# A change to a kernel

A Trainium2 kernel in Tile. Each change is traced through the code before it is run; then its result is given, and at the end why.

## The inputs

From the reference program:

~~~python
D_MODEL = 1024
BATCH = 1
SEQ = 256
DEPTH = 2
CHUNK = 64
Q_BLOCK = 128
SSD_HEADS = 16
SSD_HEAD_DIM = 64
SSD_INNER = SSD_HEADS * SSD_HEAD_DIM
SSD_GROUPS = 2
SSD_STATE = 128
SSD_CONV = 4
SSD_CONV_DIM = SSD_INNER + 2 * SSD_GROUPS * SSD_STATE
SB_HEADS = 8
SB_HEAD_DIM = 64
SB_WIDTH = SB_HEADS * SB_HEAD_DIM
MLA_HEADS = 8
MLA_Q_RANK = 256
MLA_KV_RANK = 128
MLA_NOPE = 64
MLA_ROPE = 32
MLA_V = 64
ROPE_THETA = 10000.0
FOX_HEADS = 8
FOX_HEAD_DIM = 64
FOX_WIDTH = FOX_HEADS * FOX_HEAD_DIM
EVEN_IN = SSD_INNER + SSD_CONV_DIM + SSD_HEADS + 3 * SB_WIDTH
EVEN_OUT = SSD_INNER + SB_WIDTH
ODD_IN = MLA_Q_RANK + MLA_KV_RANK + MLA_ROPE + 3 * FOX_WIDTH + FOX_HEADS
ODD_OUT = MLA_HEADS * MLA_V + FOX_WIDTH
MOE_GROUPS = 4
MOE_EXPERTS_PER_GROUP = 4
MOE_EXPERTS = MOE_GROUPS * MOE_EXPERTS_PER_GROUP
MOE_TOP_K = 2
MOE_FF = 256
DEEPNORM_ALPHA = (2.0 * DEPTH) ** 0.25
DEEPNORM_BETA = (8.0 * DEPTH) ** -0.25
LN_EPS = 1e-5
RMS_EPS = 1e-6
N_EVEN = (DEPTH + 1) // 2
def setup_inputs(seed=0):
    out = dict(first_inputs(seed))
    for name, value in second_inputs(seed + 1).items():
        if name != "x":
            out[name + "_2"] = value
    return out
def setup_inputs(seed=0):
    import zlib
    import numpy as np
    out = dict(_drawn_inputs(seed))
    spreads = {}
    factors = {'ev_d_skip': 6.202,
     'ev_norm_g': 2.96,
     'od_q_norm_g': 8.0,
     'od_kv_norm_g': 8.0,
     'moe_b_group': 8.0,
     'moe_b_expert': 4.306,
     'l1_da_q_norm_2': 3.183,
     'l1_da_k_norm_2': 3.714,
     'l1_da_lambda_q1_2': 2.964,
     'l1_da_lambda_q2_2': 3.185,
     'l1_da_subln_2': 3.279,
     'l1_moe_norm_2': 3.969}
    for name, (base, spread) in spreads.items():
        noise = np.random.default_rng([zlib.crc32(name.encode()), seed]).standard_normal(out[name].shape)
        drawn = base * np.exp(spread * noise) if base else spread * noise
        out[name] = __import__('jax').numpy.asarray(drawn.astype(out[name].dtype))
    for name, factor in factors.items():
        out[name] = (out[name] * factor).astype(out[name].dtype)
    return out
~~~

## The kernel

This version passes the check below. Parts that the changes do not touch are left out, as marked.

~~~python
import math
from contextlib import ExitStack, contextmanager, nullcontext
import numpy as np
import concourse.bass as bass
import concourse.tile as tile
from concourse import mybir
from concourse.bass import ds
from concourse._compat import with_exitstack
F32 = mybir.dt.float32
F32R = mybir.dt.float32r
BF = mybir.dt.bfloat16
I32 = mybir.dt.int32
AF = mybir.ActivationFunctionType
OP = mybir.AluOpType
AX = mybir.AxisListType
P = 128
D = 1024
S = 256
ALPHA = 4.0 ** 0.25
NEG = -1e30
CAP1 = 64
CAP2 = 128
SMALL = 5
SEQ = (0, 5, 1, 2, 6, 3, 4, 7)
LAMBDA_INIT = 0.8 - 0.6 * math.exp(-0.3)
WBUFS = dict(raw=5, wx=7)
PBUFS = dict(acc=3, tp=2, ms=2, av=1)
SPLIT = 2
AHEAD = 100
FA, FB = 0, 4
W1, WG, W2 = 20, 0, 16
FC, FD = 4, 7
DTC = 3
W0, FH = 8, 2
WP, WQ = 0, 2
H1, H2 = 0, 1
MID = 0
HB = 2
W3 = 8
XL = 1
PRE = "t4/t2/t1/t0"
ORDER = "ACDF"
BUFS = {
    "even": dict(t8=3, t4=7, t2=6, t1=2, t0=2, tz=16),
    "odd": dict(t8=4, t4=5, t2=5, t1=2, t0=6, tz=16),
    "moe1": dict(t8=3, t4=3, t2=5, t1=3, t0=4, tz=16, hz=4, beside=1),
    "sg": dict(t8=6, t4=2, t2=4, t1=1, t0=3, tz=8),
    "ffn": dict(t8=7, t4=0, t2=4, t1=1, t0=1, tz=16),
    "diff": dict(t8=0, t4=7, t2=8, t1=4, t0=8, tz=24, hd=8, acc=3, av=1),
    "moe2": dict(t8=1, t4=0, t2=5, t1=3, t0=4, tz=16, hh=7, hl=7, more=2, beside=1),
}
def two_pi_pieces():
    rest, pieces = 2.0 * math.pi, []
    for _ in range(3):
        e = math.floor(math.log2(rest))
        q = 2.0 ** (e - 7)
        piece = math.floor(rest / q) * q
        pieces.append(piece)
        rest -= piece
    pieces.append(float(np.float32(rest)))
    return pieces
class Fused:
    def __init__(self, ctx, tc, A):
        self.tc, self.nc, self.A = tc, tc.nc, A
        self.cp = ctx.enter_context(tc.tile_pool(name="consts", bufs=1))
        self.xp = ctx.enter_context(tc.tile_pool(name="xs", bufs=2))
        self.pp = ctx.enter_context(tc.tile_pool(name="psum", bufs=1, space=bass.MemoryType.PSUM))
        self.wp = ctx.enter_context(tc.tile_pool(name="weights", bufs=1))
        self.hp = ctx.enter_context(tc.tile_pool(name="inputs", bufs=1))
# ... lines 70 to 76 left out
    def phase(self, name):
        self.bufs = {**WBUFS, **PBUFS, **BUFS[name]}
        with self.tc.tile_pool(name=self.name(name), bufs=1, reuse_waits="tile") as self.ap:
            for tag in PRE.split("/") if PRE and name == "moe1" else ():
                self.T([P, {"t0": 128, "t1": 256, "t2": 512, "t4": 1024, "tz": 32}[tag]], tag=tag)
            yield
    def X(self):
        return self.xp.tile([P, 2, D], F32, name=self.name("x"), tag="x")
    def name(self, s="t"):
        self.n += 1
        return f"{s}_{self.n}"
    def T(self, shape, dtype=F32, tag=None, name=None):
        size = int(np.prod(shape[1:])) * (2 if dtype == BF else 4)
        if tag is None:
            tag = next(t for t, b in (("tz", 128), ("t0", 512), ("t1", 1024), ("t2", 2048), ("t4", 4096), ("t8", 8192)) if size <= b)
        return self.ap.tile(shape, dtype, name=self.name(tag), tag=tag, bufs=self.bufs[tag])
    def HL(self, shape, dtype=F32R):
        return self.hp.tile(shape, dtype, name=self.name("hl"), tag="hl", bufs=2)
    def PS(self, shape, tag, dtype=F32):
        return self.pp.tile(shape, dtype, name=self.name(tag), tag=tag, bufs=PBUFS[tag])
    def C(self, shape, dtype=F32):
        n = self.name("c")
        return self.cp.tile(shape, dtype, name=n, tag=n)
    def selector(self, h):
        return self.picks[:, h:h + 1].to_broadcast([96, P])
    def rows(self, src, n, width):
        nc = self.nc
        out, rest = self.T([96, width], BF), self.T([n, width])
        nc.vector.memset(out, 0.0)
        nc.vector.tensor_copy(out[0:n], src)
        self.tt(rest, src, out[0:n], OP.subtract)
        nc.vector.tensor_copy(out[32:32 + n], rest)
        self.tt(rest, rest, out[32:32 + n], OP.subtract)
        nc.vector.tensor_copy(out[64:64 + n], rest)
        return out
    def act(self, out, in_, func=AF.Copy, **kw):
        return self.nc.scalar.activation(out, in_, func, **kw)
    def tt(self, out, a, b, op):
        return self.nc.vector.tensor_tensor(out, a, b, op=op)
    def ts(self, out, a, s1, s2, op0, op1=None):
        if op1 is None:
            self.nc.vector.tensor_scalar(out, a, s1, s2, op0=op0)
        else:
            self.nc.vector.tensor_scalar(out, a, s1, s2, op0=op0, op1=op1)
    def stt(self, out, a, s, b, op0, op1, **kw):
        return self.nc.vector.scalar_tensor_tensor(out, a, s, b, op0=op0, op1=op1, **kw)
    def mm(self, out, lhsT, rhs, start, stop, **kw):
        return self.nc.tensor.matmul(out, lhsT, rhs, start=start, stop=stop, **kw)
    def mm3(self, out, h, l, wh, wl, start, stop):
        self.mm(out, h, wh, start, False)
        self.mm(out, h, wl, False, False)
        self.mm(out, l, wh, False, stop)
    def awake(self, ps, n):
        for _ in range(n):
            self.mm(ps, self.ident_bf, self.ident_bf[:, None, :].to_broadcast([P, 4, P]), True, True)
    def small_dma(self, out, in_):
        self.nc.gpsimd.dma_start(out, in_)
    def constants(self):
        nc, A = self.nc, self.A
        tmp = ExitStack()
        tp = tmp.enter_context(self.tc.tile_pool(name="setup", bufs=1))
        jp = tp.tile([P, P], I32, name="jp")
# ... lines 139 to 169 left out
        slots = tp.tile([P, P], F32, name="slots")
        ji = tp.tile([P, P], I32, name="ji")
# ... lines 172 to 175 left out
        self.before = {}
        for n in (4, 8):
            ij = tp.tile([P, n, n], I32, name=f"ij{n}")
# ... lines 179 to 186 left out
        nc, A = self.nc, self.A
        def row(ap, n):
            t = self.C([P, n])
            nc.sync.dma_start(t, ap.partition_broadcast(P))
            return t
# ... lines 192 to 202 left out
        rows, at = self.T([64, P]), 0
# ... lines 204 to 211 left out
        def turn():
            ps = self.PS([P, 64], "tp")
            self.nc.tensor.transpose(ps, rows, self.ident[0:64, 0:64])
            self.nc.vector.tensor_copy(cols, ps)
        return turn
    def gcol(self, n, k):
        i, c = self.col[n]
        return self.cols[i][:, c + k:c + k + 1]
    def halved(self, m, n):
        wx = self.wp.tile([P, 2, m, n], F32R, name=self.name("wx"), tag="wx", bufs=WBUFS["wx"])
        return wx[:, 0], wx[:, 1]
    def whole(self, *shape):
        more = self.bufs.get("more", 0)
        n, self.wholes = sum(WBUFS.values()) + more, self.wholes + 1
        if self.wholes % n < WBUFS["raw"]:
            tag = "raw"
        else:
            tag = "more" if self.wholes % n < WBUFS["raw"] + more else "wx"
        return self.piece("whole", [P, *shape], tag)
    def piece(self, name, shape, tag):
        if tag == "more":
            return self.ap.tile(shape, F32, name=self.name(name), tag=tag, bufs=self.bufs[tag])
        return self.wp.tile(shape, F32, name=self.name(name), tag=tag, bufs=WBUFS[tag])
    def slab(self, src, k, n):
        nc = self.nc
        self.raws += 1
        at = self.raws % (WBUFS["raw"] + self.bufs.get("more", 0))
        raw = self.piece("raw", [P, k, n], "raw" if at < WBUFS["raw"] else "more")
        nc.sync.dma_start(raw, src)
        m = k // SPLIT if k % SPLIT == 0 else k
        hs, ls = [], []
        for a in range(0, k, m):
            h, l = self.halved(m, n)
            hold = self.holds.pop(0) if self.holds else None
            with self.tc.issue_after(hold.ins) if hold else nullcontext():
                nc.scalar.copy(h, raw[:, a:a + m])
            fence = self.fences.pop(0) if self.fences else None
            with self.tc.issue_after(fence.ins) if fence else nullcontext():
                self.tt(l, raw[:, a:a + m], h.bitcast(F32), OP.subtract)
            hs += [h[:, i] for i in range(m)]
            ls += [l[:, i] for i in range(m)]
        return hs, ls
    def lone(self, src, k, n):
        raw = self.T([P, k, n], tag="t4")
        self.nc.sync.dma_start(raw, src)
        h, l = (self.T([P, k, n], F32R, tag="t4") for _ in range(2))
        self.split(h, l, raw)
        return [h[:, i] for i in range(k)], [l[:, i] for i in range(k)]
    def kslab(self, w, k0, nk, c0, n):
        return self.slab(w[k0 * P:(k0 + nk) * P, c0:c0 + n].rearrange("(k p) c -> p k c", p=P), nk, n)
    def split(self, h, l, src, scale=None):
        if scale is None:
            self.upper_part = self.nc.scalar.copy(h, src)
            return self.tt(l, src, h.bitcast(F32), OP.subtract)
        else:
            self.upper_part = self.act(h, src, AF.Copy, scale=scale)
            return self.stt(l, src, scale, h.bitcast(F32), OP.mult, OP.subtract)
    def transpose_split(self, x, nkb, gain=None, tag=None, early=False):
        if early:
            h, l = (self.HL([P, nkb, S]) for _ in range(2))
        else:
            h, l = (self.T([P, nkb, S], F32R, tag=tag) for _ in range(2))
        for t in range(2):
            with self.tc.high_priority(AHEAD) if t == 0 and early else nullcontext():
                self.transpose_tokens(x, t, h, l, nkb, gain)
        return h, l
    def transpose_tokens(self, x, t, h, l, nkb, gain):
        s = slice(t * P, (t + 1) * P)
        for k in range(0, nkb, 4):
            n = min(4, nkb - k)
            ps = self.PS([P, 4, P], "tp")
            for a in range(n):
                self.moved = self.nc.tensor.transpose(ps[:, a], x[:, t, (k + a) * P:(k + a + 1) * P], self.ident)
            if gain is None:
                self.turned = self.split(h[:, k:k + n, s], l[:, k:k + n, s], ps[:, 0:n])
            else:
                for a in range(n):
                    self.turned = self.split(h[:, k + a, s], l[:, k + a, s], ps[:, a], self.gcol(gain, 0 if gain == "subln" else k + a))
    def blocks(self, h, l):
        return [(h[:, k], l[:, k]) for k in range(h.shape[1])]
    def gemm_x(self, xs, w, c0, n, evac, tag="acc", late=0):
        pieces = [(hl[a:a + 4], k0 + a) for hl, k0 in xs for a in range(0, len(hl), 4)]
        ps = [self.PS([P, n], tag) for _ in range(2)]
        def part(t, i, wh, wl):
            hl = pieces[i][0]
            s = slice(t * P, (t + 1) * P)
            for k, (h, l) in enumerate(hl):
                self.mm3(ps[t], h[:, s], l[:, s], wh[k], wl[k], i == 0 and k == 0, i == len(pieces) - 1 and k == len(hl) - 1)
        held = []
        for i, (hl, k0) in enumerate(pieces):
            held.append((i, *self.kslab(w, k0, len(hl), c0, n)))
            if i < len(pieces) - late:
                for t in range(2):
                    part(t, *held[-1])
                held.pop()
        for t in range(2):
            for piece in held:
                part(t, *piece)
            evac(t, ps[t])
    def gemm_w(self, h, l, nkb, w, c0, n, evac, tag="acc"):
        wh, wl = self.kslab(w, 0, nkb, c0, n)
        ps = self.PS([P, n // P, S], tag)
        for b in range(n // P):
            for k in range(nkb):
                s = slice(b * P, (b + 1) * P)
                self.mm(ps[:, b], wh[k][:, s], h[:, k], k == 0, False)
                self.mm(ps[:, b], wl[k][:, s], h[:, k], False, False)
                self.mm(ps[:, b], wh[k][:, s], l[:, k], False, k == nkb - 1)
        evac(ps)
    def rstd(self, var, eps, scale, n=2):
        v = self.T([P, n])
        self.ts(v, var, scale, eps, OP.mult, OP.add)
        r = self.T([P, n])
        self.nc.gpsimd.tensor_tensor(r, v, self.rsq[:, 0:n], op=OP.pow)
        return r
    def rstd_log(self, var, eps, scale, shape):
        v, r, u, o = (self.T(shape) for _ in range(4))
        self.ts(v, var, scale, eps, OP.mult, OP.add)
        self.act(r, v, AF.Ln)
        self.act(r, r, AF.Exp, scale=-0.5)
        self.stt(u, r, -0.5, v, OP.mult, OP.mult)
        self.tt(u, u, r, OP.mult)
        self.stt(o, u, 1.5, r, OP.add, OP.mult)
        return o
    def rms_scale(self, x, width, eps, scratch=None):
        ss = self.T([P, 2])
        for t in range(2):
            junk = self.T([P, width]) if scratch is None else scratch[:, t]
            self.act(junk, x[:, t], AF.Square, accum_out=ss[:, t:t + 1])
        return self.rstd(ss, eps, 1.0 / width)
    def norm_rows(self, n, layer):
        rows = self.T([P, 2, D])
        for i, a in enumerate("gb"):
            self.small_dma(rows[:, i], self.A[f"{n}_{a}"][layer].partition_broadcast(P))
        return rows
    def layer_norm(self, r, rows):
        nc = self.nc
        grow, brow = rows[:, 0], rows[:, 1]
        for t in range(2):
            st, mv = self.T([P, 2, 6]), self.T([P, 2])
            for c in range(2):
                nc.vector.bn_stats(st[:, c], r[:, t, c * 512:(c + 1) * 512])
            nc.vector.bn_aggr(mv, st)
            rs = self.rstd(mv[:, 1:2], 1e-5, 1.0, 1)
            half = [slice(c * 512, (c + 1) * 512) for c in range(2)]
            for c in half:
                self.stt(r[:, t, c], r[:, t, c], mv[:, 0:1], grow[:, c], OP.subtract, OP.mult)
            for c in half:
                last = self.stt(r[:, t, c], r[:, t, c], rs, brow[:, c], OP.mult, OP.add)
        self.fences = [None] * 2 + [last] * 4
        return r
    def exp_and_log(self):
        self.tc.keep_in_program_order(self.nc.scalar.preload_act_table_set("natural_log_exp_and_others"))
    def softplus(self, x, n, out):
        a, e, w, l = (self.T([P, n]) for _ in range(4))
        self.ts(a, x, -1.0, None, OP.mult)
        self.tt(a, a, x, OP.max)
        self.act(e, a, AF.Exp, scale=-1.0)
        self.act(l, e, AF.Ln, bias=1.0)
        self.ts(w, e, 1.0, None, OP.add)
        d, q = self.T([P, n]), self.T([P, n])
        self.ts(d, w, 1.0, None, OP.subtract)
        self.ts(q, d, 1e-30, None, OP.max)
        self.nc.vector.reciprocal(q, q)
        self.tt(q, q, e, OP.mult)
        self.tt(l, l, q, OP.mult)
        self.stt(d, d, 0.0, e, OP.is_equal, OP.mult)
        self.tt(l, l, d, OP.add)
        self.stt(out, x, 0.0, l, OP.max, OP.add)
    def even_mixer(self, x):
        nc, A = self.nc, self.A
        w = A["ev_w_in"][0]
        turn = self.columns(nc.scalar, (("conv_w", A["ev_conv_w"][0].rearrange("j c -> (j c)")), ("conv_b", A["ev_conv_b"][0])))
        h, l = self.transpose_split(x, 8, early=True)
        self.fences, self.holds = [self.turned] * FH, [self.upper_part] * FH
        with self.tc.issue_after(self.moved.ins):
            self.awake(self.PS([P, 512], "av"), W0)
        xsT = self.T([P, 8, S])
        bcT = self.T([P, 4, S])
        out = [xsT[:, b] if b < 8 else bcT[:, b - 8] for b in range(12)]
        def convolve(c):
            def conv(ps):
                if c == 0:
                    turn()
                for a in range(2):
                    b, t = 2 * c + a, out[2 * c + a]
                    self.upper_part = self.act(t, ps[:, a], AF.Identity, scale=self.gcol("conv_w", 36 + b), bias=self.gcol("conv_b", b))
                    for j in range(3):
                        o = 3 - j
                        self.turned = self.stt(t[:, o:], ps[:, a, 0:S - o], self.gcol("conv_w", 12 * j + b), t[:, o:], OP.mult, OP.add)
            self.gemm_w(h, l, 8, w, 1024 + 256 * c, 256, conv)
        for c in range(DTC):
# ... lines 404 to 407 left out
        raw = self.T([P, 2, 16])
# ... lines 409 to 555 left out
    def out_proj(self, xs, w, x, r, alpha):
        for c in range(2):
            s = slice(512 * c, 512 * c + 512)
            self.gemm_x(xs, w, 512 * c, 512,
                        lambda t, ps: self.stt(r[:, t, s], x[:, t, s], alpha, ps, OP.mult, OP.add), late=2 * c)
    def ranks(self, rank, lg, sets, n):
        nc = self.nc
        shape = [P, sets, n, n]
        gt, ge = self.T(shape), self.T(shape)
        other, own = lg[:, :, None, :].to_broadcast(shape), lg[:, :, :, None].to_broadcast(shape)
        self.tt(gt, other, own, OP.is_gt)
        self.tt(ge, other, own, OP.is_ge)
        flat = [P, sets, n * n]
        mask = self.before[n].rearrange("p i j -> p (i j)")[:, None, :].to_broadcast(flat)
        nc.vector.copy_predicated(gt.rearrange("p s i j -> p s (i j)"), mask, ge.rearrange("p s i j -> p s (i j)"))
        nc.vector.tensor_reduce(rank, gt, AX.X, OP.add)
    def narrow(self, *ws, queue=None):
        n, at = sum(w.shape[1] for w in ws), 0
        raw, wc = self.C([P, 8, n]), self.C([P, 8, 2 * n], F32R)
        for w in ws:
            (queue or self.nc.gpsimd).dma_start(raw[:, :, at:at + w.shape[1]], w.rearrange("(k p) c -> p k c", p=P))
            at += w.shape[1]
        return raw, wc
    def small_proj(self, h, l, wc, out, bias=None):
        raw, wc = wc
# ... lines 581 to 596 left out
    def columns_of(self, *ws):
        n, at = sum(w.shape[1] for w in ws), 0
        wc = self.C([P, 8, n])
        for w in ws:
            self.nc.sync.dma_start(wc[:, :, at:at + w.shape[1]], w.rearrange("(k p) c -> p k c", p=P))
            at += w.shape[1]
        return wc
    def logits(self, x, w, choose, bias=None, parts=True):
        th, tl = (self.T([P, 2, D], F32R) if parts else None for _ in range(2))
        n = w.shape[2]
        out, xT = self.T([P, 2, n]), self.HL([P, 8, S], F32)
        def half(t, c):
            if parts:
                self.split(th[:, t, c:c + 512], tl[:, t, c:c + 512], x[:, t, c:c + 512])
# ... lines 611 to 630 left out
    def places(self, chosen, ne, counts=False):
        ps = self.PS([P, 2 + counts, ne], "ms")
        self.mm(ps[:, 0], self.ordered_bf, chosen[:, 0], True, True)
        self.mm(ps[:, 1], self.ones_bf, chosen[:, 0], True, False)
        self.placed = self.mm(ps[:, 1], self.ordered_bf, chosen[:, 1], False, True)
        if counts:
            self.mm(ps[:, 2], self.ones_bf, chosen[:, 0], True, False)
            self.placed = self.mm(ps[:, 2], self.ones_bf, chosen[:, 1], False, True)
        return ps
    def beyond(self, pos, gate, cap, ne):
        nc = self.nc
        over = self.T([P, 2, ne])
        limit = 1000.0 + cap - 0.5 if cap else 0.0
        self.stt(over, pos, limit, gate, OP.is_ge, OP.mult)
        far = self.T([P, 1])
        nc.vector.tensor_reduce(far, pos, AX.XY, OP.max)
        pf = self.PS([1, P], "ms")
        nc.tensor.transpose(pf, far, self.ident)
        cnt = self.T([1, 1])
        nc.vector.tensor_reduce(cnt, pf, AX.X, OP.max)
        ci = self.T([1, 1], I32)
        self.ts(ci, cnt, 0.5 - limit, 0.0, OP.add, OP.max)
        return over, ci
    def moe1(self, x, layer):
        nc, A = self.nc, self.A
        r = self.X()
        E = 16
        rank, gsel, chosen = self.T([P, 2, 5, 4]), self.T([P, 2, 4]), self.T([P, 2, 4, 4], BF)
        def choose(t, lg):
            self.ranks(rank[:, t], lg.rearrange("p (s i) -> p s i", i=4), 5, 4)
            self.ts(gsel[:, t], rank[:, t, 0], 0.5, None, OP.is_lt)
            self.stt(chosen[:, t], rank[:, t, 1:5], 1.5, gsel[:, t, :, None].to_broadcast([P, 4, 4]), OP.is_lt, OP.mult)
# ... lines 663 to 668 left out
        def one_hot(q, pos):
            return self.tt(oh[:, :, q:q + 4], self.slots_k[:, None, None, 0:CAP1].to_broadcast([P, 2, 4, CAP1]),
                           pos[:, :, q:q + 4, None].to_broadcast([P, 2, 4, CAP1]), OP.is_equal)
        one_hot(0, found)
        nc.vector.tensor_copy(pos, found)
        psr = [self.PS([P, 512], a) for a in ("acc", "acc", "acc", "av")]
# ... lines 675 to 679 left out
        order = ExitStack()
        order.enter_context(self.tc.manual_schedule(engines={mybir.EngineType.PE}))
        xgs = {}
        def gather(q, k):
            if k == 0:
                xgs[q] = self.HL([P, 8, 4, CAP1], F32)
            ps = self.PS([P, 4, CAP1], "ms" if q == 0 and k % 2 else "tp")
            for i, p in enumerate((th, tl)):
                for t in range(2):
                    self.mm(ps, p[:, t, k * P:(k + 1) * P], oh[:, t, 4 * q:4 * q + 4], i == 0 and t == 0, i == 1 and t == 1)
            if k % 2:
                nc.vector.tensor_copy(xgs[q][:, k], ps)
            else:
                nc.scalar.copy(xgs[q][:, k], ps)
        ohp = oh.rearrange("p t (q j) c -> p t q (j c)", j=2)
        beside = self.T([P, 2, P + 2 * E], F32R, tag="beside")
        def turn(p):
            ps = self.PS([P, 2, P + 2 * E], "tp")
            for t in range(2):
                self.mm(ps[:, t], ohp[:, t, p], beside[:, t], True, True)
            gcol = self.T([P, 1])
            for j in range(2):
                r = slice(64 * j, 64 * j + 64)
                nc.vector.tensor_reduce(gcol[r], ps[r, :, P + 2 * p + j::E], AX.XY, OP.add)
            oht = self.T([P, 2, P], F32R)
            nc.scalar.copy(oht, ps[:, :, 0:P])
            return gcol, oht.rearrange("p t c -> p (t c)")
        def up(p, a, ps):
            ws = []
            for j in range(2):
                w = self.whole(4, 2, 256)
                for i, n in enumerate(("moe_w_gate", "moe_w_up")):
                    nc.sync.dma_start(w[:, :, i], A[n][layer, 2 * p + j, 512 * a:512 * a + 512].rearrange("(k p) c -> p k c", p=P))
                ws.append(w)
            for k in range(4):
                for j in range(2):
                    self.mm(ps[64 * j:64 * j + 64], xgs[p // 2][:, 4 * a + k, 2 * (p % 2) + j], ws[j][:, k],
                            a == 0 and k == 0, a == 1 and k == 3)
        def product(ps):
            hid = self.T([P, 256])
            self.act(hid, ps[:, 0], AF.Silu)
            self.tt(hid, hid, ps[:, 1], OP.mult)
            return hid
        def fold(hid):
            ps, hs = self.PS([P, 2, P], "tp"), self.T([P, 2, P])
            for f in range(2):
                nc.tensor.transpose(ps[:, f], hid[:, f * P:(f + 1) * P], self.ident)
            nc.scalar.copy(hs, ps)
            return hs
        def down(p, hs, gcol):
            ws, parts = [], []
            for j in range(2):
                ws.append(self.whole(2, D))
                nc.sync.dma_start(ws[j], A["moe_w_down"][layer, 2 * p + j].rearrange("(k p) c -> p k c", p=P))
            for c in range(2):
                ps = self.PS([P, 512], "tp")
                for f in range(2):
                    for j in range(2):
                        r = slice(64 * j, 64 * j + 64)
                        self.mm(ps[r], hs[:, f, r], ws[j][:, f, 512 * c:512 * c + 512], f == 0, f == 1)
                yh, yl = self.T([P, 512], F32R), self.T([P, 512], F32R)
                self.split(yh, yl, ps, gcol)
                parts.append((yh, yl))
            return parts
        def scatter(p, oht, parts):
            for t in range(2):
                o = oht[:, t * P:(t + 1) * P]
                for c, (yh, yl) in enumerate(parts):
                    self.mm(psr[2 * t + c], o, yh, p == 0, False)
                    self.mm(psr[2 * t + c], o, yl, False, p == E // 2 - 1)
        for k in range(8):
            gather(0, k)
        one_hot(4, pos)
        mx, ex = self.T([P, 10, 1]), self.T([P, 10, 4])
        nc.vector.tensor_reduce(mx, sets, AX.X, OP.max)
        self.tt(ex, sets, mx.to_broadcast([P, 10, 4]), OP.subtract)
        self.act(ex, ex, AF.Exp)
        ev = ex.rearrange("p (t s) i -> p t s i", t=2)
        two = self.T([P, 2, 4, 4])
        for t in range(2):
            self.stt(two[:, t], rank[:, t, 1:5], 1.5, ev[:, t, 1:5], OP.is_lt, OP.mult)
        den, gs = self.T([P, 2, 4]), self.T([P, 2, 1])
        nc.vector.tensor_reduce(den, two, AX.X, OP.add)
# ... lines 763 to 768 left out
        gate = gate.rearrange("p t g i -> p t (g i)")
        nc.scalar.copy(beside[:, :, 0:P], self.ident[:, None, :].to_broadcast([P, 2, P]))
        self.split(beside[:, :, P:P + E], beside[:, :, P + E:], gate)
        one_hot(8, pos)
        one_hot(12, pos)
        hid, later = None, None
        for p in range(E // 2 + 1):
            more = p < E // 2
            ahead = iter([(p // 2 + 1, 4 * (p % 2) + k) for k in range(4)] if p < 6 else [])
            def some(at):
                for _ in range(ORDER.count(at) if at else 4):
                    for i in ahead:
                        gather(*i)
                        break
# ... lines 783 to 786 left out
            if p:
                hs = fold(hid)
            if later:
                scatter(*later)
                later = None
                some("B")
            if more:
                back = turn(p)
                some("C")
                up(p, 1, psu)
                some("D")
                hid = product(psu)
            if p:
                later = (p - 1, given[1], down(p - 1, hs, given[0]))
            some("")
            given = back
            if p == 1:
                over, cnt = self.beyond(pos, gate, CAP1, E)
            if p == 6:
                rows = self.norm_rows("ln2", layer)
        scatter(*later)
        order.close()
        for t in range(2):
            for c in range(2):
                s = slice(512 * c, 512 * c + 512)
                self.stt(r[:, t, s], x[:, t, s], ALPHA, psr[2 * t + c], OP.mult, OP.add)
        with self.overflow(self.lone, cnt, lambda: self.transpose_split(x, 8, early=True), over, r, E, 256, A["moe_w_gate"][layer], A["moe_w_up"][layer], A["moe_w_down"][layer]):
            pass
        return self.layer_norm(r, rows)
    @contextmanager
    def overflow(self, load, cnt, inputs, over, r, ne, ff, wg, wu, wd):
        nc, tc = self.nc, self.tc
        n = nc.values_load(cnt, min_val=0, max_val=S)
        with tc.If(n > 0):
            hT, lT = inputs()
            with tc.For_i(0, ne) as e:
                g = self.T([P, 2])
                for t in range(2):
                    nc.vector.tensor_copy(g[:, t:t + 1], over[:, t, ds(e, 1)])
                with tc.For_i(0, ff // P) as c:
                    pair = []
                    for w in (wg, wu):
                        src = w[ds(e, 1), :, ds(c * P, P)].rearrange("o (k p) c -> p (o k) c", p=P)
                        h, l = load(src, 8, P)
                        ps = self.PS([P, S], "ms")
                        for k in range(8):
                            self.mm(ps, h[k], hT[:, k], k == 0, False)
                            self.mm(ps, l[k], hT[:, k], False, False)
                            self.mm(ps, h[k], lT[:, k], False, k == 7)
                        pair.append(ps)
                    hid = self.T([P, S])
                    self.act(hid, pair[0], AF.Silu)
                    self.tt(hid, hid, pair[1], OP.mult)
                    hh, hl = self.T([P, S], F32R), self.T([P, S], F32R)
                    self.split(hh, hl, hid)
                    h, l = load(wd[ds(e, 1), ds(c * P, P), :].rearrange("o p d -> p o d"), 1, D)
                    for t in range(2):
                        for a in range(2):
                            s = slice(512 * a, 512 * a + 512)
                            ps = self.PS([P, 512], "tp")
                            self.mm3(ps, hh[:, t * P:(t + 1) * P], hl[:, t * P:(t + 1) * P], h[0][:, s], l[0][:, s], True, True)
                            self.stt(r[:, t, s], ps, g[:, t:t + 1], r[:, t, s], OP.mult, OP.add)
            yield
    def masked(self, ps, n, mask, stop=False):
        return self.mm(ps[:, :, n - P:n], self.ident_bf, mask[:, None, :].to_broadcast([P, 2, P]), True, stop, skip_group_check=True)
    def more(self, ps, lhsT, rhs, stop=False):
        return self.mm(ps, lhsT, rhs, False, stop, skip_group_check=True)
    def softmax(self, ps, nh, ns, scale):
        nc = self.nc
        mx = self.T([P, nh])
        nc.vector.tensor_reduce(mx, ps, AX.X, OP.max)
        self.ts(mx, mx, -scale, None, OP.mult)
        e, s = self.T([P, nh, ns]), self.T([P, nh])
        for i in range(nh):
            self.act(e[:, i], ps[:, i], AF.Exp, scale=scale, bias=mx[:, i:i + 1], accum_out=s[:, i:i + 1])
        nc.vector.reciprocal(s, s)
        return e, s
    def probs_T(self, p0, p1):
        ps = self.PS([P, 384], "tp")
        self.nc.tensor.transpose(ps[:, 0:128], p0, self.ident)
        self.nc.tensor.transpose(ps[:, 128:256], p1[:, 0:128], self.ident)
        self.nc.tensor.transpose(ps[:, 256:384], p1[:, 128:256], self.ident)
        pT = self.T([P, 384])
        self.nc.scalar.copy(pT, ps)
        return pT
    def rope(self, x1, x2, cos, sin, shape):
        a, b, c, d = (self.T(shape) for _ in range(4))
        self.tt(a, x1, cos, OP.mult)
        self.tt(b, x2, sin, OP.mult)
        self.tt(c, x2, cos, OP.mult)
        self.tt(d, x1, sin, OP.mult)
        self.tt(x1, a, b, OP.subtract)
        self.tt(x2, c, d, OP.add)
    def odd_mixer(self, x):
        nc, A = self.nc, self.A
        w = A["od_w_in"][0]
        h, l = self.transpose_split(x, 8, early=True)
        cs = self.T([P, 2, 2, 16])
        self.small_dma(cs, A["mla_rope"].rearrange("(t p) i c -> p t i c", p=P))
# ... lines 886 to 917 left out
            def kv(t, ps, c=c):
                p = ps.rearrange("p (h d) -> p h d", d=P)
                nc.scalar.copy(km[:, t, 4 * c:4 * c + 4, 0:64], p[:, :, 0:64])
                nc.vector.tensor_copy(vm[:, t, 4 * c:4 * c + 4], p[:, :, 64:128])
# ... lines 922 to 935 left out
        def mla_score(sets):
            for ps, t, n, pair in sets:
                self.masked(ps, n, self.chunk_bf)
            for ps, t, n, pair in sets:
                for j, hd in enumerate(pair):
                    self.more(ps[:, j], qT[0:96, hd, t * P:(t + 1) * P], kT[0:96, hd, 0:n], j == 1)
        def fox_score(sets):
            for ps, t, n, pair in sets:
                self.masked(ps, n, self.causal_bf)
                for j, hd in enumerate(pair):
                    last = self.more(ps[:, j], self.selector(hd), nfh[:, 0:n])
            with self.tc.issue_after(last.ins):
                for j in range(2):
                    for ps, t, n, pair in sets:
                        hd = pair[j]
                        r = slice(64 * (hd % 2), 64 * (hd % 2) + 64)
                        self.more(ps[:, j], fq[r, hd // 2, t * P:(t + 1) * P], fk[r, hd // 2, 0:n], j == 1)
        def attend(sets, score, scale, v, o):
            pT = {}
            steps = [(t, n, pair) for t, n in ((0, P), (1, S)) for pair in sets]
# ... lines 956 to 985 left out
    def token_scale(self, x):
        nc = self.nc
        ms = self.T([P, 2])
        for t in range(2):
            st, mv = (self.hp.tile(z, F32, name=self.name("st"), tag=f"st{len(z)}", bufs=2) for z in ([P, 2, 6], [P, 2]))
            for c in range(2):
                nc.vector.bn_stats(st[:, c], x[:, t, c * 512:(c + 1) * 512])
            nc.vector.bn_aggr(mv, st)
            self.stt(ms[:, t:t + 1], mv[:, 0:1], mv[:, 0:1], mv[:, 1:2], OP.mult, OP.add)
        return self.rstd(ms, 1e-6, 1.0)
    def token_row(self, col):
        ps = self.PS([P, S], "ms")
        for t in range(2):
            self.mm(ps[:, t * P:(t + 1) * P], col[:, t:t + 1].to_broadcast([P, P]), self.ident, True, True)
        row = self.T([P, S])
        self.nc.scalar.copy(row, ps)
        return row[:, None, :].to_broadcast([P, 2, S])
    def normed(self, x):
        y, rs = self.T([P, 2, D]), self.token_scale(x)
        for t in range(2):
            self.ts(y[:, t], x[:, t], rs[:, t:t + 1], None, OP.mult)
        return y
    def spatial_mixer(self, x):
        nc, A = self.nc, self.A
# ... lines 1010 to 1030 left out
            def ev(t, ps, c=c):
                s = slice(512 * c, 512 * c + 512)
                self.act(v[t][:, s], ps, AF.Gelu_apprx_tanh, scale=rx[:, t:t + 1])
                junk = self.T([P, 512])
                self.act(junk, v[t][:, s], AF.Square, accum_out=ss[:, t, c:c + 1])
# ... lines 1036 to 1062 left out
    def dense_ffn(self, x):
        A = self.A
# ... lines 1065 to 1084 left out
        nc, A = self.nc, self.A
# ... lines 1086 to 1110 left out
        self.act(cos, ang, AF.Sin, scale=0.5)
# ... lines 1112 to 1122 left out
    def diff_attention(self, x):
        nc, A = self.nc, self.A
# ... lines 1125 to 1134 left out
            def ev(t, ps):
                p = ps.rearrange("p (h d) -> p h d", d=64)
                self.tt(o[:, t], p, gains[i][:, None, :].to_broadcast([P, 8, 64]), OP.mult)
                sq = self.T([P, 8, 64])
                self.act(sq, p, AF.Square)
                nc.vector.tensor_reduce(ss[:, t], sq, AX.X, OP.add)
# ... lines 1141 to 1147 left out
        def turned(o):
            oT = self.T([P, 4, S])
            f = o.rearrange("p t h d -> p t (h d)")
            for b in range(0, 4, 2):
                ps = self.PS([P, 2, S], "tp")
                for j in range(2):
                    for t in range(2):
                        nc.tensor.transpose(ps[:, j, t * P:(t + 1) * P], f[:, t, (b + j) * P:(b + j + 1) * P], self.ident)
                nc.scalar.copy(oT[:, b:b + 2], ps)
            return oT
        def inputs(c):
            q, rq = project(0, c)
            k, rk = project(1, c)
            self.tt(k, k, rk[:, :, :, None].to_broadcast([P, 2, 8, 64]), OP.mult)
            return turned(q), rq, turned(k)
        def values(c):
            v = self.T([P, 2, 512])
            self.gemm_x([(self.blocks(h, l), 0)], w, 2048 + 512 * c, 512,
                        lambda t, ps: self.act(v[:, t], ps, AF.Copy, scale=rx[:, t:t + 1]))
            return v
        def weights(qT, rq, kT, hp):
            es = []
            for t, n in ((0, P), (1, S)):
                pair = [self.PS([P, 2, n], "ms") for _ in range(2)]
                for ps in pair:
                    last = self.masked(ps, n, self.causal_bf)
                with self.tc.issue_after(last.ins):
                    for j in range(2):
                        for c, ps in enumerate(pair):
                            r = slice(64 * c, 64 * c + 64)
                            self.more(ps[:, j], qT[r, hp + j, t * P:(t + 1) * P], kT[r, hp + j, 0:n], j == 1)
                for c, ps in enumerate(pair):
                    rows = rq[:, t].rearrange("p (h c) -> p h c", c=2)[:, hp:hp + 2, c]
                    mx = self.T([P, 2])
                    nc.vector.tensor_reduce(mx, ps, AX.X, OP.max)
                    self.stt(mx, mx, -1.0, rows, OP.mult, OP.mult)
                    e, s = self.T([P, 2, n]), self.T([P, 2])
                    for j in range(2):
                        self.act(e[:, j], ps[:, j], AF.Exp, scale=rows[:, j:j + 1], bias=mx[:, j:j + 1], accum_out=s[:, j:j + 1])
                    es.append((e, s))
            probs, inv = [], self.T([P, 2, 2])
            for t in range(2):
                (e0, s0), (e1, s1) = es[2 * t:2 * t + 2]
                nc.vector.reciprocal(s1, s1)
                ratio = self.T([P, 2])
                self.stt(ratio, s1, neg_lam, s0, OP.mult, OP.mult)
                nc.vector.reciprocal(inv[:, t], s0)
                for j in range(2):
                    self.stt(e0[:, j], e1[:, j], ratio[:, j:j + 1], e0[:, j], OP.mult, OP.add)
                probs.append(e0)
            return probs, inv
        def attend(probs, v, hp):
            pso = self.PS([P, 2, 2, P], ("av", "ms")[hp // 2])
            for j in range(2):
                pT = self.probs_T(*(e[:, j] for e in probs))
                vh = slice((hp + j) * P, (hp + j) * P + P)
                self.mm(pso[:, 0, j], pT[:, 0:128], v[:, 0, vh], True, True)
                self.mm(pso[:, 1, j], pT[:, 128:256], v[:, 0, vh], True, False)
                self.mm(pso[:, 1, j], pT[:, 256:384], v[:, 1, vh], False, True)
            return pso
        def finish(pso, inv):
            o, sq, ss, inv2 = self.T([P, 2, 2, P]), self.T([P, 2, 2, P]), self.T([P, 2, 2]), self.T([P, 2, 2])
            self.tt(inv2, inv, inv, OP.mult)
            self.act(sq, pso, AF.Square)
            nc.vector.tensor_reduce(ss, sq, AX.X, OP.add)
            self.tt(ss, ss, inv2, OP.mult)
            rs = self.rstd_log(ss, 1e-6, 1.0 / P, [P, 2, 2])
            self.tt(inv2, inv, rs, OP.mult)
            self.tt(o, pso, inv2[:, :, :, None].to_broadcast([P, 2, 2, P]), OP.mult)
            return self.blocks(*self.transpose_split(o.rearrange("p t h d -> p t (h d)"), 2, "subln", "hd"))
        heads = []
        for c in range(2):
            given = inputs(c)
            both = [weights(*given, hp) for hp in (0, 2)]
            v = values(c)
            outs = [attend(probs, v, hp) for hp, (probs, _) in zip((0, 2), both)]
            for pso, (_, inv) in zip(outs, both):
                heads += finish(pso, inv)
        r = self.X()
        self.out_proj([(heads, 0)], A["l1_da_w_out_2"], x, r, 1.0)
        return r
    def moe2(self, x, out):
        nc, A = self.nc, self.A
        E, FF = 8, 3584
        names = "l1_moe_w_gate_2", "l1_moe_w_up_2", "l1_moe_w_down_2"
        self.wholes = self.raws = -1
        lg, rank, chosen = self.T([P, 2, 8]), self.T([P, 2, 8]), self.T([P, 2, 8], BF)
        def choose(t, lg):
            self.ranks(rank[:, t:t + 1], lg[:, None], 1, 8)
            self.ts(chosen[:, t], rank[:, t], 1.5, None, OP.is_lt)
        raw, _, _ = self.logits(x, self.rt2_w, choose, parts=False)
        rx = self.token_scale(x)
        found, slot = self.places(chosen, E, True), self.T([P, 2, E])
        oh = self.T([P, 2, E, CAP2], F32R)
        def one_hot(p, n, at):
            if p < SMALL:
                return self.tt(oh[:, :, p:p + n], self.slots_k[:, None, None, :].to_broadcast([P, 2, n, CAP2]),
                               at.to_broadcast([P, 2, n, CAP2]), OP.is_equal)
            for i in range(n):
                o = oh[:, :, p + i].rearrange("p t (j c) -> p t j c", c=CAP1)
                self.tt(o, self.slots_k[:, None, None, 0:CAP1].to_broadcast([P, 2, 2, CAP1]),
                        at[:, :, i:i + 1].to_broadcast([P, 2, 2, CAP1]), OP.is_equal)
# ... lines 1250 to 1254 left out
        ohf = oh.bitcast(F32)
        psr = [self.PS([P, 512], a) for a in ("acc", "acc", "acc", "av")]
        order = ExitStack()
        order.enter_context(self.tc.manual_schedule(engines={mybir.EngineType.PE}))
        inputs, known = {}, {}
        self.awake(psr[3], W2)
        with self.tc.issue_after(self.placed.ins):
            self.awake(psr[3], WQ)
        def gather(p, k):
            if k == 0:
                xp = self.HL([P, 2, 8, CAP2])
                inputs[p] = xp[:, 0], xp[:, 1]
            xH, xL = inputs[p]
            ps = self.PS([P, CAP2], "ms" if p == 0 and k % 2 else "tp")
            for t in range(2):
                self.mm(ps, x[:, t, k * P:(k + 1) * P], ohf[:, t, p], t == 0, t == 1)
            last = self.split(xH[:, k], xL[:, k], ps, self.gcol("l1_moe", k))
            if p == 0:
                self.awake(psr[3], WG)
            return last
        def gather_small(p, k):
            if k == 0:
                inputs[p] = self.xp.tile([P, 8, E - p, CAP1], F32, name=self.name("xg"), tag="x")
            ps = self.PS([P, E - p, CAP1], "tp")
            for t in range(2):
                self.mm(ps, x[:, t, k * P:(k + 1) * P], ohf[:, t, p:E, 0:CAP1], t == 0, t == 1)
            self.act(inputs[p][:, k], ps, AF.Copy, scale=self.gcol("l1_moe", k))
        def source(p, i, k0, nk, c0, n):
            w = A[names[i]][0:1] if p == 0 else A[names[i]][ds(known[p], 1)]
            return w[:, k0 * P:(k0 + nk) * P, c0:c0 + n].rearrange("o (k p) c -> p (o k) c", p=P)
        def up(p, c, i):
            xH, xL = inputs[p]
            ps = self.PS([P, 512], "ms")
            for a in range(2):
                wh, wl = self.slab(source(p, i, 4 * a, 4, 512 * c, 512), 4, 512)
                if a == MID:
                    while middle:
                        middle.pop(0)()
                for k in range(4):
                    self.mm3(ps, xH[:, 4 * a + k], xL[:, 4 * a + k], wh[k], wl[k],
                             a == 0 and k == 0, a == 1 and k == 3)
            return ps
        def up_small(p, c):
# ... lines 1298 to 1309 left out
            return ps
        def turn(hid, hids):
            ps = self.PS([P, 4, P], "tp")
            for i in range(4):
                nc.tensor.transpose(ps[:, i], hid[:, i * P:(i + 1) * P], self.ident)
            hh, hl = self.T([P, 4, P], F32R, tag="hh"), self.T([P, 4, P], F32R, tag="hl")
            self.split(hh, hl, ps)
            hids.append((hh, hl))
        def turn_small(hid, hids):
            ps = self.PS([P, 4, CAP1], "tp")
            for i in range(4):
                nc.tensor.transpose(ps[:, i], hid[64:128, i * P:(i + 1) * P], self.ident[64:128, 64:128])
            hids.append(self.T([P, 4, CAP1], tag="hh"))
            nc.scalar.copy(hids[-1], ps)
        def scatter(first, last, c, oht, yh, yl):
            for t in range(2):
                s = oht[:, t * P:(t + 1) * P]
                self.mm(psr[2 * t + c], s, yh, first, False)
                self.mm(psr[2 * t + c], s, yl, False, last)
        def scatter_small(first, last, oht, yh, yl):
            for t in range(2):
                for y in (yh, yl):
                    for c in range(2):
                        r = slice(64 * c, 64 * c + 64)
                        self.mm(psr[2 * t + c], oht[r, t * P:(t + 1) * P], y[r], first and y is yh, last and y is yl)
        beside = self.T([P, 2, P + 2 * E + 2], F32R, tag="beside")
        def columns(p, scol=None):
            ps = self.PS([P, 2, P + 2 * E + 2], "tp")
            for t in range(2):
                self.mm(ps[:, t], oh[:, t, p], beside[:, t], True, True)
            gcol, oht = self.T([P, 1]), self.T([P, 2, P], F32R)
            if scol is not None:
                nc.vector.tensor_reduce(scol, ps[:, :, P + 2 * E:], AX.XY, OP.add)
            nc.vector.tensor_reduce(gcol, ps[:, :, P + p:P + 2 * E:E], AX.XY, OP.add)
            nc.scalar.copy(oht, ps[:, :, 0:P])
            return gcol, oht.rearrange("p t c -> p (t c)")
        later, middle = [], []
        def catch_up():
            while later:
                f, args = later.pop(0)
                f(*args)
# ... lines 1351 to 1353 left out
        for at, p in enumerate(SEQ):
# ... lines 1355 to 1358 left out
            def some():
                for f, args in ahead:
                    f(*args)
                    break
# ... lines 1363 to 1396 left out
                    def by_place(v):
                        o, m = self.T([P, 2, E]), self.T([P, 2, E, E])
                        self.tt(m, v[:, :, None, :].to_broadcast([P, 2, E, E]), to[:, None].to_broadcast([P, 2, E, E]), OP.mult)
                        nc.vector.tensor_reduce(o, m, AX.X, OP.add)
                        return o
# ... lines 1402 to 1471 left out
def host_constants():
    freq = np.float32(10000.0) ** (-(np.arange(0, 32, 2, dtype=np.float32) / np.float32(32)))
    ang = np.arange(S, dtype=np.float32)[:, None] * freq.astype(np.float32)[None, :]
    rope = np.stack([np.cos(ang), np.sin(ang)], 1).astype(np.float32)
    f2 = np.float32(1.0) / (np.float32(500000.0) ** (np.arange(0, 16, 2, dtype=np.float32) / np.float32(16)))
    return {"mla_rope": rope, "rope_freq": f2.astype(np.float32)}
_HOST = host_constants()
# ... lines 1479 to 1482 left out
    for layer, mixer in enumerate((k.even_mixer, k.odd_mixer)):
# ... lines 1484 to 1492 left out
_INS = [
# ... lines 1494 to 1505 left out
_OUTS = [((1, S, D), 'float32')]
def kernel(**inputs):
# ... lines 1508 to 1511 left out
    arrays, A = {}, {}
    given = {n: np.ascontiguousarray(inputs[n]) for n in _INS}
    given.update(_HOST)
    for name, a in given.items():
        arrays[f"in_{name}_dram"] = a
        A[name] = nc.dram_tensor(f"in_{name}_dram", a.shape, mybir.dt.from_np(a.dtype), kind="ExternalInput").ap()
    outs = []
    for i, (shape, dtype) in enumerate(_OUTS):
        outs.append(nc.dram_tensor(f"out_{i}_dram", shape, mybir.dt.from_np(np.dtype(dtype)), kind="ExternalOutput").ap())
# ... lines 1521 to 1525 left out
~~~

## The check

Each version is built for the chip and then run in the instruction-level simulator with its race detector on. The run must end, and the outputs must be finite and agree with the reference within bounds. A version can fail by a data race, a semaphore race, a deadlock, NaN or inf, wrong values, a read of memory that it has not written, or a refusal by the build. The simulator fills memory that was never written with NaN and refuses most reads of bytes that still belong to an earlier tile. Tile gives a tile its slot at its first write; tiles of one tag take their slots in the order in which the code first writes them, while other ready work may be reordered; a deadlock over slots is found when the kernel is built.

## Change 1, to the kernel above

~~~diff
--- before.py
+++ after.py
@@ -356,7 +356,6 @@
             half = [slice(c * 512, (c + 1) * 512) for c in range(2)]
             for c in half:
                 self.stt(r[:, t, c], r[:, t, c], mv[:, 0:1], grow[:, c], OP.subtract, OP.mult)
-            for c in half:
                 last = self.stt(r[:, t, c], r[:, t, c], rs, brow[:, c], OP.mult, OP.add)
         self.fences = [None] * 2 + [last] * 4
         return r
@@ -742,9 +741,9 @@
                 parts.append((yh, yl))
             return parts
         def scatter(p, oht, parts):
-            for t in range(2):
-                o = oht[:, t * P:(t + 1) * P]
-                for c, (yh, yl) in enumerate(parts):
+            for c, (yh, yl) in enumerate(parts):
+                for t in range(2):
+                    o = oht[:, t * P:(t + 1) * P]
                     self.mm(psr[2 * t + c], o, yh, p == 0, False)
                     self.mm(psr[2 * t + c], o, yl, False, p == E // 2 - 1)
         for k in range(8):
@@ -802,16 +801,21 @@
             given = back
             if p == 1:
                 over, cnt = self.beyond(pos, gate, CAP1, E)
+            if p == 3:
+                for t in range(2):
+                    self.act(r[:, t], x[:, t], AF.Copy, scale=ALPHA)
             if p == 6:
                 rows = self.norm_rows("ln2", layer)
+                order.close()
+                with self.overflow(self.lone, cnt, lambda: self.transpose_split(x, 8, tag="t8"), over, r, E, 256, A["moe_w_gate"][layer], A["moe_w_up"][layer], A["moe_w_down"][layer]):
+                    pass
+                order.enter_context(self.tc.manual_schedule(engines={mybir.EngineType.PE}))
         scatter(*later)
         order.close()
         for t in range(2):
             for c in range(2):
                 s = slice(512 * c, 512 * c + 512)
-                self.stt(r[:, t, s], x[:, t, s], ALPHA, psr[2 * t + c], OP.mult, OP.add)
-        with self.overflow(self.lone, cnt, lambda: self.transpose_split(x, 8, early=True), over, r, E, 256, A["moe_w_gate"][layer], A["moe_w_up"][layer], A["moe_w_down"][layer]):
-            pass
+                self.tt(r[:, t, s], r[:, t, s], psr[2 * t + c], OP.add)
         return self.layer_norm(r, rows)
     @contextmanager
     def overflow(self, load, cnt, inputs, over, r, ne, ff, wg, wu, wd):
~~~

### Trace

1. Hunks in diff order.
- `layer_norm`: the two `for c in half` loops become one. It touches `r`, `mv`, `rs`, `rows` and the instruction saved as `last`.
- `scatter`: loop order changes from t outer to c outer. It touches the four `psr` banks and their start/stop flags.
- Loop of `moe1`, `p == 3`: new ScalarE writes of `r[:, t]` from `x`.
- Loop of `moe1`, `p == 6`: `order.close()`, the whole `overflow` block with h/l now in tag `t8` instead of `hl`, then `manual_schedule` entered again. Tags used inside are t8, t4, t1, tz, PSUM `ms` and `tp`, and weight reads.
- Tail: the `stt` with ALPHA becomes `tt` add onto `r`, and `overflow` leaves the tail.

2. `layer_norm`. For c=0 the code computes (r-mean)*g, then times rs plus b, on columns 0..511. For c=1 it does the same on 512..1023. `bn_stats` for both halves and `bn_aggr` come before either write in the same t, so the statistics are not taken from altered data. `last` is still the t=1, c=1 second `stt`. Consecutive same-engine reads of just-written `r` carry a real dependency that needs a semaphore, according to the Trainium skill's VectorE page. These are ordinary tile accesses, and Tile supplies that wait. The arithmetic per element is unchanged.

3. `scatter`. Old bank order is psr[0], psr[1], psr[2], psr[3]; new order is 0, 2, 1, 3. For each bank, p=0 gives start on the yh product and no start on yl. p=1..6 give neither flag, and p=7 stops on yl. Each `psr` is [P, 512] F32, or 2048 bytes, so it fills one bank. Could one start clear another sum? It clears its own bank only, and no second sum is in that bank. `oht` and `parts` are the same tiles. Closed by `psr[2 * t + c]`, which names each bank once.

4. `p == 3` and the tail. `r = self.X()` is first written by `self.act(r[:, t], x[:, t], AF.Copy, scale=ALPHA)`, for all 1024 columns of t=0 and t=1. The overflow reads `r[:, t, s]` at p=6, so the bytes exist. Overflow adds g*y, and the tail adds psr. The sum is ALPHA*x + overflow + psr, as before up to rounding order. The tail's `tt` has one PSUM input and one SBUF input, which VectorE accepts. Tag `x` has two slots, and moe1 prints only x and r as users.

5. Order of data at p=6. `over, cnt` come from p=1, so both exist. `x` is live. Weight loads in `lone` use t4: raw, h, l, each 8*128*4 = 4096 bytes, against t4=3. `ExitStack.close` followed by another `enter_context` is legal Python.

6. PSUM at p=6. Tags are acc=3, av=1, tp=2, ms=2. The four `psr` hold acc and av throughout. Inside overflow, `pair` needs two `ms` banks. `psu` is allocated in unprinted lines, but its readers are both in `product(psu)`, issued before the block, so its slot can be given back. `tp` tiles of `down(5)` are consumed by `self.split(yh, yl, ps, gcol)` before the block. There is no evident shortage here.

7. Tag t8 at p=6. moe1 gives `t8=3`. Sizes: `th`, `tl` are [P, 2, D] F32R = 8192 bytes each; `rows` is [P, 2, D] F32 = 8192. `oh` is allocated in an unprinted line, but its uses index 16 experts, 2 token halves and CAP1=64. At four bytes that is 2*16*64*4 = 8192, again t8. Gathers run ahead for p=0..5 only, so th and tl are finished by p=6. `rows` is written first and takes one of their slots. `oh` is still needed by `turn(7)` through `ohp[:, t, p]`. The lambda asks for `self.T([P, nkb, S], F32R, tag=tag)` twice, 8*256*4 = 8192 each.

8. Can both be had? Slots are oh, rows, one free. h takes the free one. l needs oh or rows to end. rows is read in `layer_norm`, after `r` is complete, which includes the overflow's writes of `r`. oh ends with `turn(7)`, written after the If block, and its `tp` tile comes in tag order behind the block's `tp` tiles. The If block is scheduled as a unit. l waits for work that waits for the block. This rests partly on the dtype of `oh`, which is not printed, so a second tag is checked.

9. Tag t1, `t1=3`, limit 1024 bytes. Printed users: `oht` [P, 2, P] F32R = 1024; `hid` [P, 256] = 1024; `hs` [P, 2, P] = 1024. State at the end of p=6:
- `later = (5, given[1], ...)` holds oht(5), read by `scatter` at p=7.
- `back` from `turn(6)` holds oht(6), read by `scatter` at p=8.
- `hid = product(psu)` holds hid(6), read by `fold` at p=7.

All three slots are therefore held by tiles with readers after the block.

10. Does that count contradict the passing code? At p=7 the ordinary loop has hs(6), oht(6), oht(7) and hid(7), four tiles for three slots. There hid(7) can wait until `down(6)` on TensorE has read hs(6), and `down(6)` does not need hid(7), so the wait ends. The passing count is consistent.

11. Same test for the block. Inside, `hid = self.T([P, S])` is 1024 bytes, tag t1, followed by `hh, hl`, also t1. The inner hid needs oht(5), oht(6) or hid(6) to finish. oht(5) ends at `scatter(5)`; hid(6) ends at `fold(hid)`, whose `PS(..., "tp")` is first written after the block's own `tp` tiles and whose `hs` is a t1 tile after the inner ones; oht(6) ends later still. `scatter(5)` follows `fold` on the TensorE once `manual_schedule` is entered again. None can come ahead of the block. In the old placement all of these had been read by `scatter(*later)` before overflow began. Even with one slot free, hid, hh and hl need three together, because `self.tt(l, src, h.bitcast(F32), OP.subtract)` reads hid while writing hl.

12. Does a zero count save it? `with tc.If(n > 0)` is a run-time branch, but its tiles still need slots when the kernel is built, so the cycle exists whatever `cnt` holds.

13. Weighing. The layer norm, scatter and residual edits close on their data. The moved overflow block asks for t1 slots, and by size t8 slots, held by tiles whose last readers are after the block. The t1 cycle rests on printed lines alone and holds on every schedule. The expected first failure is a slot deadlock found at build time, ahead of any numeric result.

Verdict before the run: it deadlocks (chance of passing: 4 in 100).

### Result

The version deadlocked.

~~~text
DeadlockException: Deadlock detected!
Tile t8_448_2668 (needed by I-2667, BassTileConditionalBlock from kernel.py::824) is waiting for a slot of tag 't8' of pool 'moe1_246' (bufs=3); only 2 of that tag's slots are held (by t8_271_1898, t8_447_2649), but this control-flow block can't start until as many are free as its body uses.
Tile wx_522_3012 (needed by I-3013, InstTensorCopy from kernel.py::247) is waiting for a slot of tag 'wx' of pool 'weights' (bufs=7); all of that tag's slots are held by whole_475_2826, whole_481_2858, whole_482_2861, whole_484_2875, whole_485_2877, whole_494_2910, whole_495_2912.
Tile raw_579_3321 (needed by I-3322, InstDMACopy from kernel.py::240) is waiting for a slot of tag 'raw' of pool 'weights' (bufs=5); all of that tag's slots are held by raw_521_3010, raw_524_3042, raw_566_3200, raw_570_3258, whole_474_2823.
If the tiles on a line above must be live at the same time, raise bufs= for their tag or give some of them another tag.
  line 1525, in kernel: with _tile.TileContext(nc) as tc:
~~~

## Trying a fix

Step 8 found it: t8_448_2668 is the block's h, and with bufs=3 the two held slots (likely oh and rows) leave one where the body uses two. Steps 9 to 11 give t1's shortage. The repair must run the block after the last scatter, freeing both tags.

~~~diff
--- before.py
+++ after.py
@@ -807,10 +807,8 @@
             if p == 6:
                 rows = self.norm_rows("ln2", layer)
-                order.close()
-                with self.overflow(self.lone, cnt, lambda: self.transpose_split(x, 8, tag="t8"), over, r, E, 256, A["moe_w_gate"][layer], A["moe_w_up"][layer], A["moe_w_down"][layer]):
-                    pass
-                order.enter_context(self.tc.manual_schedule(engines={mybir.EngineType.PE}))
         scatter(*later)
         order.close()
+        with self.overflow(self.lone, cnt, lambda: self.transpose_split(x, 8, tag="t8"), over, r, E, 256, A["moe_w_gate"][layer], A["moe_w_up"][layer], A["moe_w_down"][layer]):
+            pass
         for t in range(2):
             for c in range(2):
~~~

After `scatter(*later)`, only `rows` holds a t8 slot, so h and l fit in three, and every oht, hid and hs of t1 has had its last reader. The block still adds onto the scaled r before psr is added. The four psr banks now stay live across it, but it uses only ms and tp, two banks each. Left-out t8 or t4 users and the changed rounding order remain small risks. Chance of passing: 87 in 100.

The patched version passed the check.

The pass confirms that the block's slots suffice after the last scatter. It separates `t8` from `t1` no further, and the patched version was not run on a chip. The fault is cured, at the price of the `p == 6` placement. "must run the block after the last scatter" is false: the message itself offers more `bufs` or another tag. That `rows` alone holds a `t8` slot there guesses at left-out lines.

## Why change 1 failed

The deciding rule comes from the message: a control-flow block starts only when as many slots of a tag are free as its body uses for tiles first written in it. A holder whose last reader must wait for the block cannot end first. `layer_norm` reads `rows` only with the finished `r`, and `turn(7)` reads `oh`, likely the other holder, into a `tp` tile that comes in tag order behind the block's own. Standing after the block in the code is not enough: the message's `whole` tiles, numbered after the block's h, already hold slots. In the passing kernel the block stood after the last scatter and took h and l from tag `hl` of another pool.

On a chip. The build stops while the instructions are being ordered, so no program exists and nothing reaches a chip.

The trace in hindsight. The trace's verdict was right. Steps 7 and 8 decided it. Step 8 rested on the unprinted dtype of `oh`, and the message's two held tiles support it. Its words "h takes the free one" are false: the message shows h itself waiting with a slot free, because the block must have both slots before it starts.

Step 13 put `t1` first and `t8` only "by size"; the message names `t8` and no `t1` tile. Its words "rests on printed lines alone" go too far: lines of the loop before `fold(hid)` are left out, likely with the making of `psu`. The `t1` count of three recounts correctly from the printed lines, but no run isolates it: the patched version frees both tags at once.

Step 6's finding of no evident PSUM shortage also leaned on the unprinted `psu`; the message names no PSUM tag.

To carry over. When a conditional block is moved into the middle of a loop, count for each tag the slots its body uses against the tiles whose last reader must wait for the block, through its result, through the slot order of a tag that both use, or through other work that waits for it. The block starts only when as many slots of a tag are free as its body uses, less those that its tiles already hold.
